# A change to a kernel

A Trainium2 kernel in raw Bass. Each change is traced through the code before it is run; then its result is given, and at the end why.

## The inputs

From the reference program:

~~~python
D_MODEL = 1024
BATCH = 1
SEQ = 256
DEPTH = 2
D_MIX = D_MODEL
MLA_HEADS = 4
MLA_NOPE = 128
MLA_ROPE = 64
MLA_V = 128
Q_LORA = 384
KV_LORA = 256
ROPE_BASE = 10000.0
Q_BLOCK = 128
MLA_W = MLA_HEADS * MLA_V
POOL_WINDOWS = (2, 4, 8, 16)
POOL_GROUPS = 4
POOL_CH = 64
POOL_W = POOL_GROUPS * POOL_CH
M_HEADS = 4
M_HEAD_DIM = 64
M_W = M_HEADS * M_HEAD_DIM
M_CONV = 4
M_CHUNK = 64
D_FF = 2816
FFN_CONV = 3
LN_EPS = 1e-5
RMS_EPS = 1e-6
ALPHA = (2 * DEPTH) ** 0.25
BETA = (8 * DEPTH) ** -0.25
IN_SIZES = (Q_LORA, KV_LORA, MLA_ROPE, POOL_W, M_W, M_W, M_W, M_HEADS, M_HEADS)
D_IN = Q_LORA + KV_LORA + MLA_ROPE + POOL_W + 3 * M_W + 2 * M_HEADS
CHUNK = 64
N_PREV_CHUNKS = 8
BAND = (N_PREV_CHUNKS + 1) * CHUNK
BAND_PAD = N_PREV_CHUNKS * CHUNK
D_CONV = D_MODEL // 2
D_ATT = D_MODEL - D_CONV
D_MIX_2 = D_CONV + D_ATT
HEAD_DIM = 64
N_HEADS = D_ATT // HEAD_DIM
CONV_WIDTH = 31
MAX_REL = 128
N_REL = 2 * MAX_REL + 1
D_IN_COLS = 2 * D_CONV + 3 * D_ATT
N_EXPERTS = 8
def setup_inputs(seed=0):
    out = dict(first_inputs(seed))
    for name, value in second_inputs(seed + 1).items():
        if name != "x":
            out[name + "_2"] = value
    return out
def setup_inputs(seed=0):
    import zlib
    import numpy as np
    out = dict(_drawn_inputs(seed))
    spreads = {}
    factors = {'g_qn': 8.0,
     'g_kvn': 8.0,
     's_pool': 8.0,
     'b_mconv': 8.0,
     'b_i': 8.0,
     'g_mh': 8.0,
     'b_fconv': 4.993,
     'norm_mix_g_2': 8.0,
     'norm_ffn_g_2': 3.49,
     'conv_b_2': 5.883,
     'conv_ln_g_2': 8.0,
     'conv_ln_b_2': 8.0,
     'q_norm_g_2': 8.0,
     'k_norm_g_2': 8.0,
     'moe_b_router_2': 31.698}
    for name, (base, spread) in spreads.items():
        noise = np.random.default_rng([zlib.crc32(name.encode()), seed]).standard_normal(out[name].shape)
        drawn = base * np.exp(spread * noise) if base else spread * noise
        out[name] = __import__('jax').numpy.asarray(drawn.astype(out[name].dtype))
    for name, factor in factors.items():
        out[name] = (out[name] * factor).astype(out[name].dtype)
    return out
~~~

## The kernel

This version passes the check below. Parts that the changes do not touch are left out, as marked.

~~~python
from contextlib import ExitStack
import concourse.bass as bass
import numpy as np
from concourse import mybir
F32 = mybir.dt.float32
F32R = mybir.dt.float32r
I32 = mybir.dt.int32
U32 = mybir.dt.uint32
ALU = mybir.AluOpType
ACT = mybir.ActivationFunctionType
AX_X = mybir.AxisListType.X
S = 256
# ... lines 13 to 16 left out
NJ = FF // 128
# ... lines 18 to 52 left out
    def up(self, *names):
        self.n += 1
        for name in names:
            self.value[name] = self.n
        return self.sem, 1
# ... lines 58 to 80 left out
    def wait_ge(self, sem, value):
        if value > self.seen.get(sem.name, 0):
            self.seen[sem.name] = value
            self.eng.wait_ge(sem, value)
class Norm:
    def __init__(self, name, src, kt, about, eps, ready, before, direct=2, sq="ACT"):
        self.name, self.src, self.kt, self.about, self.eps = name, src, kt, about, eps
        self.ready, self.before, self.direct, self.sq = ready, before, direct, sq
def build(nc, t, dense=False):
    with ExitStack() as ctx:
# ... lines 91 to 98 left out
        XC = sb("XC", [128, 8, S])
        SQ = sb("SQ", [128, 8, S])
        assert nc.sbuf_base == hT_at + 4 * 3 * 2048
        RS = sb("RS", [128, 3, S])
        RSTD = sb("RSTD", [128, 3, S])
# ... lines 104 to 121 left out
        small = sb("small", [128, 128])
# ... lines 123 to 144 left out
        PS = [ctx.enter_context(nc.psum_tensor(f"bank{i}", [128, 512], F32)) for i in range(8)]
# ... lines 146 to 153 left out
        p_w, p_norm, p_lstm, p_mla, p_mod, p_att, p_rout = (
            Signal(sem(n)) for n in ("weights_used", "norm_sums", "lstm_products", "mla_products", "mod_sums",
                                     "att_products", "route_products"))
        a_hi, a_norm, a_proj, a_lstm, a_mla, a_mix, a_ffn, a_mod, a_att, a_rout = (
            Signal(sem(n)) for n in ("weights_hi", "norm_act", "proj_out", "lstm_act", "mla_act", "mix_hi", "ffn_act",
                                     "mod_act", "att_act", "route_act"))
        v_lo, v_norm, v_proj, v_lstm, v_mla, v_mix, v_res, v_ffn, v_mod, v_tap, v_att, v_rout, v_win = (
# ... lines 161 to 173 left out
        def C(name):
            o, w = CST[name]
            return cst[:, o:o + w]
# ... lines 177 to 179 left out
        ident, ones = C("ident"), C("ones")
# ... lines 181 to 197 left out
        def bc(ap, n):
            return ap.unsqueeze(1).broadcast_to([128, n, S])
# ... lines 200 to 257 left out
        at = 0
# ... lines 259 to 290 left out
        QP, _, KR = ar.get(2, S), ar.get(2, S), ar.get(2, S)
# ... lines 292 to 322 left out
        rest = ar.get((AREN - ar.at) // 128, 128)
# ... lines 324 to 327 left out
        QT = flat(XC[:, :, :]).rearrange("p (i c) -> p i c", i=4)
        SQT = flat(SQ[:, :, :]).rearrange("p (i c) -> p i c", i=4)
        ssum, sdev, sinv = (st2[:, 96 + 16 * i:112 + 16 * i] for i in range(3))
        ar = Arena()
        HN = ar.get(2, 1024)
        HNH, HNL = over("hnh", 0, 2, 1024), flat(HL[:, :, :]).rearrange("p (i c) -> p i c", i=2)
        SELT = over("selt", ar.at, NE, S)
# ... lines 335 to 337 left out
        YSH = over("ysh", ar.at, 1024)
        ar.get(1024)
        sv = small[:, :]
        lg, mx8 = sv[:, 0:16].rearrange("p (i e) -> p i e", i=2), sv[:, 16:32].rearrange("p (i e) -> p i e", i=2)
        ixf, dif, ex = sv[:, 32:36].rearrange("p (i e) -> p i e", i=2), sv[:, 36:38], sv[:, 38:40]
        w0, w1, wden = sv[:, 40:42], sv[:, 42:44], sv[:, 44:46]
        msk, cmb = sv[:, 48:64].rearrange("p (i e) -> p i e", i=2), sv[:, 64:80].rearrange("p (i e) -> p i e", i=2)
        pos, oh = sv[:, 80:96].rearrange("p (i e) -> p i e", i=2), sv[:, 96:104]
        cmx, oh1 = sv[:, 104:105], sv[:, 112:120]
        wsl = sv[:, 16:24]
# ... lines 348 to 353 stand in the diff
            return lambda k: v_res("out", l, k)
        def after_down(l):
            return lambda k: v_res("down", l, k)
        N = {}
        N["ln0"] = Norm("ln0", xT, 8, True, "eps5", x_in, None)
        N["ln1", 0] = Norm(("ln1", 0), xT, 8, True, "eps5", after_out(0), "ln0")
        N["ln2", 0] = Norm(("ln2", 0), xT, 8, True, "eps5", after_down(0), ("ln1", 0))
        N["ln1", 1] = Norm(("ln1", 1), xT, 8, True, "eps5", after_out(1), ("ln2", 0))
        N["ln2", 1] = Norm(("ln2", 1), xT, 8, True, "eps5", after_down(1), ("ln1", 1))
        N["rms0", 0] = Norm(("rms0", 0), xT, 8, False, "eps6", lambda k: a_norm(("ln2", 1), "dst", k), ("ln2", 1), direct=8,
                            sq="DVE")
        N["cln", 0] = Norm(("cln", 0), CA, 4, True, "eps6", lambda k: conv_made(0, k), ("rms0", 0), direct=4)
        N["rms1", 0] = Norm(("rms1", 0), xT, 8, False, "eps6", lambda k: v_res("out2", 0, k), ("cln", 0))
        N["rms0", 1] = Norm(("rms0", 1), xT, 8, False, "eps6", lambda k: v_res("down2", k), ("rms1", 0))
        N["cln", 1] = Norm(("cln", 1), CA, 4, True, "eps6", lambda k: conv_made(1, k), ("rms0", 1), direct=4)
        N["rms1", 1] = Norm(("rms1", 1), xT, 8, False, "eps6", lambda k: v_res("out2", 1, k), ("cln", 1))
        def out_done(l, k):
            return (v_norm, ("ln1", l), "xc", k) if k else (v_res, "out", l, k)
        def down_done(l, k):
            return (v_norm, ("ln2", l), "xc", k) if k else (v_res, "down", l, k)
        def conv_made(l, m):
            return a_att("conv", l, m) if m >= 2 else v_tap("conv", l, m)
        def squared(s, k):
            return v_norm(s.name, "sq", k) if s.sq == "DVE" else a_norm(s.name, "sq", k)
        def ready_h(s, k):
            return v_norm(s, "hl", k)
        IN = {0: "ln0", 1: ("ln2", 0)}
        BANK = {}
        def pe_program(pe):
            freed, held, at = [[] for _ in range(8)], set(), [0]
            def take(*name, until):
                while at[0] % 8 in held:
                    at[0] += 1
                i = at[0] % 8
                at[0] += 1
                for signal, *end in freed[i]:
                    pe.wait_ge(*signal(*end))
                freed[i] = until
                BANK[name] = i
                return PS[i]
            def mm(out, lhsT, rhs, start, stop):
                return pe.matmul(out, lhsT, rhs, start=start, stop=stop, skip_group_check=True)
# ... lines 396 to 403 left out
            def whole_h(k):
                return a_norm(made[0], "dst", k)
            def norm_tile(s, k):
                if s.about and k == 0:
                    b = take(s.name, "pilot", until=[(v_norm, s.name, "xc", s.kt - 1)])
                    held.add(BANK[s.name, "pilot"])
                    pe.wait_ge(s_cst, 16)
                    pe.wait_ge(*s.ready(0))
                    mm(b[:, 0:S], C("i128"), s.src[:, 0, :], True, True).then_inc(*p_norm.up((s.name, "pilot")))
            def busy(n, *name):
                b = take("busy", *name, until=[])
# ... lines 415 to 446 stand in the diff
                w = raw_tile(n)
                pe.wait_ge(*ARRIVED[n])
                for k in range(8):
                    pe.wait_ge(*whole_h(k))
                    for m in range(2):
                        tm = mm(b[:, S * m:S * m + S], w[:, k, 128 * m:128 * m + 128], hT[:, k, :], k + m == 0, k == 7)
                tm.then_inc(*p_w.up(("raw", n), (*key, 0), (*key, 1)))
            def pair(key, src, until):
                n = CH[key]
                b = take(*key, until=until)
                for m in range(2):
                    w = half(n, m)
                    for k in range(8):
                        pe.wait_ge(*ready_h(src, k))
                        tm = mm3(b[:, S * m:S * m + S], [x[:, k, :] for x in w], H(k), k == 0, k == 7)
                    tm.then_inc(*p_w.up(("half", n, m), (*key, m)))
            def pair_by_tiles(key, src, until):
# ... lines 464 to 466 left out
                for m in range(2):
                    w = half(n, m)
                    for k in range(8):
                        pe.wait_ge(*ready_h(src, k))
# ... lines 471 to 501 left out
            def modulation():
                for _ in range(11):
                    yield
                for l in range(DEPTH):
                    for g in range(6):
                        b = take("mod", l, g, until=[(v_mod, "mod", l, g)])
                        pe.wait_ge(*v_mod("acc", 8 * (6 * l + g) + 7))
# ... lines 509 to 520 left out
            for l in range(DEPTH):
                src = IN[l]
# ... lines 523 to 525 left out
                def sums(name, squares, ks, until):
# ... lines 527 to 622 left out
                for h in range(4):
                    b = take("selh", l, h, until=[(v_lstm, "ex1", l, h)])
                    pe.wait_ge(*v_lstm("M", l))
                    mm(b[:, 0:S], C("selh")[:, 128 * h:128 * h + 128], xT[:, 7, :], True, True).then_inc(*p_lstm.up(("selh", l, h)))
# ... lines 627 to 680 left out
                for p in range(2):
                    for i in range(2):
                        tm = pe.transpose(b[:, S * p + 128 * i:S * p + 128 * i + 128], CV[:, i, 128 * p:128 * p + 128], ident)
# ... lines 684 to 692 left out
                norm_finish(N["ln1", l])
                for j in range(NJ):
                    if j == 0:
                        pair_whole(("w_up", l, 0), [(v_ffn, "gated", "w_down", l, 0)])
                    else:
                        pair(("w_up", l, j), ("ln1", l), [(v_ffn, "gated", "w_down", l, j)])
                    next(mod)
                for m in range(8):
# ... lines 701 to 707 stand in the diff
                pair_whole(("w_in2", l, 0), [(v_att, "z", l, 0)])
                for c in range(1, 3):
                    pair(("w_in2", l, c), src, [(v_att, "z", l, c)])
                def rows_of(x, bb, cs=range(2)):
                    for c in cs:
                        n = CH["w_in2", l, 4 + 2 * x + c]
                        for h_ in range(2):
# ... lines 715 to 721 left out
                def turned(x):
                    for i in range(2):
                        b = take("qkT", l, x, i, until=[(a_att, "qk", l, x, i)])
                        pe.wait_ge(*v_att("unit", l, x, i))
                        for c in range(4):
                            tm = pe.transpose(b[:, 128 * c:128 * c + 128], QT[:, 2 * x + i, 128 * c:128 * c + 128], ident)
# ... lines 728 to 766 left out
                for h in range(8):
                    b = take("pT2", l, h, until=[(a_att, "pt", l, h)])
                    for x, (u, p) in enumerate((at_of(UNITS2, S2, h, 0), at_of(UNITS2, S2, h, 1), at_of(UNITS2, S2, h, 1))):
                        pe.wait_ge(*v_att("divided", l, u))
                        lo = 128 * (x == 2)
                        tm = pe.transpose(b[:, 128 * x:128 * x + 128], p[:, lo:lo + 128], ident)
# ... lines 773 to 775 left out
                for k in range(4):
                    norm_tile(N["cln", l], k)
# ... lines 778 to 789 left out
                bout = take("w_out2", l, 0, until=[(v_res, "out2", l, 1)])
                turn = [0]
                def half_out(m, ks):
                    w = half(n0, m)
                    for k in ks:
                        pe.wait_ge(*v_mix("mix2", l, k))
                        tm = mm3(bout[:, S * m:S * m + S], [x[:, k, :] for x in w], H(k), m == 0 and k == 4, k == 3)
                    return tm
# ... lines 798 to 804 stand in the diff
                    single(("w_out2", l, c), lambda k: v_mix("mix2", l, k), lambda m: [(v_res, "out2", l, 2 * c + m)])
                norm_finish(N["rms1", l])
                if l == 1:
                    break
                for j in range(NJ):
                    if j == 0:
                        pair_whole(("ffn_gu", 0), [(v_ffn, "gated", "ffn_down", 0)])
# ... lines 812 to 825 left out
            for i in range(2):
                for g in range(2):
                    b = take("hn", i, g, until=[(v_rout, "hnl", i, g)])
                    for k in range(4):
                        tm = pe.transpose(b[:, 128 * k:128 * k + 128], hT[:, 4 * g + k, 128 * i:128 * i + 128], ident)
# ... lines 831 to 844 left out
        def act_split(a, n, used=p_w, made=a_hi, halves=range(2)):
            a.wait_ge(*ARRIVED[n])
            for i in halves:
                hi, _, part, before = HALVES[n, i]
                if before is not None:
                    a.wait_ge(*used("half", *before))
                a.activation(hi, part, ACT.Copy).then_inc(*made.up(("hi", n, i)))
        def act_program(a):
            def split(n, halves=range(2)):
                act_split(a, n, halves=halves)
            def ahead(n):
                m = n + 1 + (n + 1 in WHOLE)
                if n not in WHOLE and m <= first_moe and chunks[m][3] is not None:
                    split(m)
            def two_ahead(n):
                if n + 2 not in WHOLE and n + 2 < first_moe and chunks[n + 2][3] is not None:
                    split(n + 2)
            def norm_tile(s, k):
                if k == s.kt - 1:
                    a.wait_ge(s_cst, 16)
                    a.activation(small[:, 127:128], C("eps5"), ACT.Sqrt)
                if s.sq == "ACT":
                    src = XC if s.about else s.src
                    a.wait_ge(*(v_norm(s.name, "xc", k) if s.about else s.ready(k)))
# ... lines 869 to 883 stand in the diff
                for k in range(8):
                    a.wait_ge(*v_norm(s.name, "nrm", k))
                    a.activation(dst[:, k, :], XC[:, k, :], ACT.Identity, bias=bias(k), scale=gain(k)).then_inc(
                        *a_norm.up((s.name, "dst", k)))
                if not then:
                    for k in range(0, 8, 2):
                        a.wait_ge(*a_norm(s.name, "dst", k + 1))
                        a.activation(HH[:, k:k + 2, :], dst[:, k:k + 2, :], ACT.Copy).then_inc(
                            *a_norm.up((s.name, "hh", k), (s.name, "hh", k + 1)))
            def proj(name, dst, b, func=ACT.Copy, scale=1.0):
                a.activation(dst, b, func, scale=scale).then_inc(*a_proj.up(name))
            def hi_of_mix(k, src, name):
                a.activation(HH[:, k, :], src, ACT.Copy).then_inc(*a_mix.up(name))
# ... lines 897 to 904 left out
            for l in range(DEPTH):
# ... lines 906 to 923 left out
                a.activation(dev4[:, 0:2], PS[BANK["q_sums", l]][:, 0:2], ACT.Sqrt, bias=C("eps6"), scale=1.0 / 384).then_inc(
                    *a_mla.up(("dev_q", l)))
                a.wait_ge(*p_mla("kv_sums", l))
                a.activation(dev4[:, 2:4], PS[BANK["kv_sums", l]][:, 0:2], ACT.Sqrt, bias=C("eps6"), scale=1.0 / 256).then_inc(
# ... lines 928 to 941 left out
                a.activation(ee, ee, ACT.Ln, bias=1.0).then_inc(*a_lstm.up(("ee", l)))
# ... lines 943 to 955 left out
                def soften(us):
                    for u in us:
# ... lines 958 to 960 left out
                        for i in range(nh):
                            a.activation(s3[:, i, :], s3[:, i, :], ACT.Exp, bias=st[:, 16 * u + 4 + i:16 * u + 5 + i],
                                         scale=1.0, accum_out=st[:, 16 * u + 8 + i:16 * u + 9 + i]).then_inc(
                                *a_mla.up(("exp", l, u, i)))
                soften((0, 1))
                for x, dst in enumerate((QM, KM)):
                    a.wait_ge(*p_lstm("qk", l, x))
                    a.activation(dst[:, :, :], two(PS[BANK["qk", l, x]][:, :]), ACT.Copy,
                                 scale=1.0 if x == 0 else 0.125).then_inc(*a_lstm.up(("qk", l, x)))
# ... lines 970 to 973 left out
                a.activation(floor, b[:, 8:16], ACT.Exp, scale=-1.0).then_inc(*a_lstm.up(("floor", l)))
# ... lines 975 to 979 left out
                for h in range(4):
                    a.wait_ge(*v_lstm("ex0", l, h))
                    a.activation(EX[:, h, 0:S], EX[:, h, 0:S], ACT.Exp, bias=acol[:, h:h + 1], scale=-1.0).then_inc(
                        *a_lstm.up(("ex0", l, h)))
                    a.wait_ge(*v_lstm("ex1", l, h))
                    a.activation(EX[:, h, S:384], EX[:, h, S:384], ACT.Exp, bias=acol[:, 4 + h:5 + h], scale=-1.0).then_inc(
# ... lines 986 to 1003 left out
                a.activation(HM2, HM, ACT.Square).then_inc(*a_lstm.up(("hm2", l)))
# ... lines 1005 to 1009 left out
                a.activation(hdev, tot, ACT.Sqrt, bias=C("eps5"), scale=1.0 / 64).then_inc(*a_lstm.up(("hdev", l)))
# ... lines 1011 to 1026 left out
                for j in range(NJ):
# ... lines 1028 to 1032 left out
                    a.activation(gc, b[:, S:512], ACT.Identity, bias=W(f"b_fconv{l}", j),
                                 scale=W(f"w_fconv{l}", 2 * NJ + j)).then_inc(*a_ffn.up(("tap", l, j)))
# ... lines 1035 to 1046 left out
                        norm_tile(N["ln2", l], k)
# ... lines 1048 to 1052 left out
            def rms_modulated(which, l):
# ... lines 1054 to 1056 left out
                a.wait_ge(*v_norm(s.name, "amod"))
                affine(s, hT, lambda k: amod[:, which, k:k + 1], lambda k: modT[:, l, sh + k:sh + k + 1],
                       then=(which, l) == (1, 1))
            for l in range(DEPTH):
# ... lines 1061 to 1068 left out
                def diagonals(m, lo, hi):
# ... lines 1070 to 1072 left out
                    for s in range(lo, hi):
                        a.activation(DG[m][s], ident, ACT.Copy, scale=W(f"conv_w{l}", 31 * m + 30 - s)).then_inc(
                            *a_att.up(("diag", l, m, s)))
                def convolved(m):
                    a.wait_ge(*p_att("taps", l, m))
                    a.activation(CA[:, m, :], PS[BANK["taps", l, m]][:, 0:S], ACT.Identity, bias=W(f"conv_b{l}", m)).then_inc(
                        *a_att.up(("conv", l, m)))
                def squares(x):
                    for i in range(2):
                        a.wait_ge(*p_w("rows", l, x, i, 1, 1))
                        a.activation(SQT[:, 2 * x + i, :], PS[BANK["rows", l, x, i]][:, :], ACT.Square).then_inc(
                            *a_att.up(("sq", l, x, i)))
                def unit_heads(x):
                    a.wait_ge(*v_att("ssum", l, x))
                    a.activation(sdev, ssum, ACT.Sqrt, bias=C("eps6"), scale=1.0 / 64).then_inc(*a_att.up(("sdev", l, x)))
                def turned(x):
                    for i in range(2):
                        a.wait_ge(*p_att("qkT", l, x, i))
                        a.activation(QK[x][:, :, 128 * i:128 * i + 128],
                                     PS[BANK["qkT", l, x, i]][:, :].rearrange("p (c s) -> p c s", c=4), ACT.Copy,
                                     scale=W(f"{'qk'[x]}n_g{l}")).then_inc(*a_att.up(("qk", l, x, i)))
# ... lines 1094 to 1133 left out
                    norm_tile(N["cln", l], k)
# ... lines 1135 to 1139 left out
                for j in range(2):
                    for m in (2 * j, 2 * j + 1):
                        a.wait_ge(*v_norm(s.name, "nrm", m))
                        a.activation(XC[:, m, :], XC[:, m, :], ACT.Silu, bias=W(f"cln_b{l}", m),
                                     scale=W(f"cln_g{l}", m)).then_inc(*a_norm.up((s.name, "silu", m)))
                        a.wait_ge(*a_norm(s.name, "silu", m))
# ... lines 1146 to 1183 left out
        def select(v, e):
            v.wait_ge(*v_rout("pos"))
            v.wait_ge(*a_norm(("rms1", 1), "dst", 7))
            for i in range(2):
                v.tensor_scalar(PSEL[:, i, e, :], iota, pos[:, i, e:e + 1], None, ALU.is_equal).then_inc(*r_vec.up(("select", e)))
        def dve_split(v, n, made=a_hi, done=v_lo, halves=range(2)):
            for i in halves:
                hi, lo, part, _ = HALVES[n, i]
                v.wait_ge(*made("hi", n, i))
                v.tensor_tensor(lo, part, hi.bitcast(F32), ALU.subtract).then_inc(*done.up(("lo", n, i)))
        def dve_program(v):
# ... lines 1195 to 1203 left out
            def norm_add(s, i, k):
                x = SQ if i else XC if s.about else s.src
                if k == 1:
                    if s.before is not None:
                        v.wait_ge(*p_norm(s.before, "sums"))
                    v.wait_ge(*(squared(s, 0) if i else v_norm(s.name, "xc", 0)))
                else:
                    v.wait_ge(*v_norm(s.name, "acc", i, k - 1))
                v.wait_ge(*(squared(s, k) if i else v_norm(s.name, "xc", k)))
                v.tensor_tensor(RSTD[:, 1 + i, :], x[:, 0, :] if k == 1 else RSTD[:, 1 + i, :], x[:, k, :], ALU.add).then_inc(
                    *v_norm.up((s.name, "acc", i, k)))
            def less_pilot(s, k):
                if k:
                    v.wait_ge(*p_norm(s.name, "pilot"))
                    v.scalar_tensor_tensor(xT[:, k, :], hT[:, k, :], ALPHA, PS[BANK[s.name, "pilot"]][:, 0:S], ALU.mult,
                                           ALU.subtract).then_inc(*v_norm.up((s.name, "pre", k)))
            def residual(s, k, b, done, name):
                v.wait_ge(*done)
                if k:
                    v.wait_ge(*v_norm(s.name, "pre", k))
                    v.tensor_tensor(XC[:, k, :], xT[:, k, :], b, ALU.add).then_inc(*v_norm.up((s.name, "xc", k)))
                else:
                    v.scalar_tensor_tensor(xT[:, 0, :], hT[:, 0, :], ALPHA, b, ALU.mult, ALU.add).then_inc(*v_res.up(name))
            def norm_tile(s, k, made=False):
                src = s.src
                if not made:
                    v.wait_ge(*s.ready(k))
                if s.about and not made:
                    v.wait_ge(*p_norm(s.name, "pilot"))
                    v.tensor_tensor(XC[:, k, :], src[:, k, :], PS[BANK[s.name, "pilot"]][:, 0:S], ALU.subtract).then_inc(
                        *v_norm.up((s.name, "xc", k)))
                if s.sq == "DVE":
                    v.tensor_tensor(SQ[:, k, :], src[:, k, :], src[:, k, :], ALU.mult).then_inc(*v_norm.up((s.name, "sq", k)))
                lim = s.kt - s.direct
                if s.about and 0 < k < lim:
                    norm_add(s, 0, k)
                if 1 < k <= lim and k - 1 < lim:
                    norm_add(s, 1, k - 1)
            def diagonal(cols2, out):
                return v.tensor_tensor(two(out), ident.unsqueeze(1).broadcast_to([128, 2, 128]),
                                       cols2.unsqueeze(2).broadcast_to([128, 2, 128]), ALU.mult)
            def norm_finish(s):
                js = [(2 * j, 2 * j + 2) for j in range(s.kt // 2)]
                src = s.src
                b = PS[BANK[s.name, "sums"]]
                def centred(j):
                    lo, hi = js[j]
                    v.wait_ge(*p_norm(s.name, "mean"))
                    v.scalar_tensor_tensor(XC[:, lo:hi, :], bc(PS[BANK[s.name, "mean"]][:, 0:S], 2), -1.0 / s.kt, XC[:, lo:hi, :], ALU.mult,
# ... lines 1253 to 1266 stand in the diff
                            centred(j)
# ... lines 1268 to 1274 stand in the diff
                    v.wait_ge(*a_norm(s.name, "hh", k + 1))
                    v.tensor_tensor(HL[:, k:k + 2, :], hT[:, k:k + 2, :], HH[:, k:k + 2, :].bitcast(F32), ALU.subtract).then_inc(
                        *v_norm.up((s.name, "hl", k), (s.name, "hl", k + 1)))
            def modulation():
                def add(l, g):
                    v.wait_ge(*p_mod("mod", l, g))
                    v.wait_ge(s_vec, 16)
# ... lines 1282 to 1284 left out
                for n in range(96):
                    k, at = n % 8, side_acc[n // 8 % 2]
                    v.wait_ge(s_side[n % 2], 16 * (n // 2 + 1))
                    if k == 0:
# ... lines 1289 to 1291 left out
                        v.tensor_scalar(at, side_in[n % 2], cact[:, 0:1], None, ALU.mult).then_inc(*v_mod.up(("acc", n)))
                    else:
                        v.wait_ge(*v_mod("acc", n - 1))
                        v.scalar_tensor_tensor(at, side_in[n % 2], cact[:, k:k + 1], at, ALU.mult, ALU.add).then_inc(
                            *v_mod.up(("acc", n)))
# ... lines 1297 to 1304 left out
            def low_of_mix(k, src, name):
                v.wait_ge(*a_mix(*name))
                v.tensor_tensor(HL[:, k, :], src, HH[:, k, :].bitcast(F32), ALU.subtract).then_inc(*v_mix.up(name))
            def rotated(l, b, dst, key, before):
# ... lines 1309 to 1312 left out
                v.tensor_tensor(t53, two(b[:, :]), bc(C("cos"), 2), ALU.mult).then_inc(*v_proj.up(("cos", l, key)))
                v.tensor_tensor(t54, two(b[:, :]), bc(C("sin"), 2), ALU.mult).then_inc(*v_proj.up(("rot", l, key)))
                v.wait_ge(*v_proj("rot", l, key))
                v.tensor_tensor(dst[:, 0, :], T5[:, 0, 0:S], T5[:, 1, S:512], ALU.subtract).then_inc(*v_proj.up(("rot0", l, key)))
                v.tensor_tensor(dst[:, 1, :], T5[:, 0, S:512], T5[:, 1, 0:S], ALU.add).then_inc(*v_proj.up(("rotated", l, key)))
            def softmax(l, u, S_u, b, nh, scale, bias, stat, products, made, exps):
# ... lines 1319 to 1321 left out
                v.scalar_tensor_tensor(s3, b[:, :].rearrange("p (h k) -> p h k", h=nh), scale, bias, ALU.mult, ALU.add).then_inc(
# ... lines 1323 to 1327 left out
                def divide():
                    v.wait_ge(*exps("exp", l, u, nh - 1))
                    v.reciprocal(ri, sm).then_inc(*made.up(("ri", l, u)))
                    v.wait_ge(*made("ri", l, u))
                    v.tensor_tensor(s3, s3, ri.unsqueeze(2).broadcast_to([128, nh, 512 // nh]), ALU.mult).then_inc(
# ... lines 1333 to 1340 left out
            for l in range(DEPTH):
# ... lines 1342 to 1345 left out
                v.reciprocal(inv4[:, 0:2], dev4[:, 0:2]).then_inc(*v_mla.up(("inv_q", l)))
                v.wait_ge(*v_mla("inv_q", l))
                diagonal(inv4[:, 0:2], RS[:, 1, :]).then_inc(*v_mla.up(("diag", l, 0)))
                v.wait_ge(*a_mla("dev_kv", l))
                v.reciprocal(inv4[:, 2:4], dev4[:, 2:4]).then_inc(*v_mla.up(("inv_kv", l)))
                v.wait_ge(*v_mla("inv_kv", l))
                diagonal(inv4[:, 2:4], RS[:, 2, :]).then_inc(*v_mla.up(("diag", l, 1)))
# ... lines 1353 to 1360 left out
                if l == 0:
                    v.reduce_sum(rowh, ident.rearrange("p (h r) -> p h r", h=4), AX_X).then_inc(*v_mla.up(("rowh",)))
                v.wait_ge(*v_mla("rowh"))
                v.wait_ge(*v_proj("rotated", l, "kr"))
                for i in range(2):
                    v.tensor_tensor(BD[i], KR[:, i, :].unsqueeze(1).broadcast_to([128, 4, S]),
                                    rowh.unsqueeze(2).broadcast_to([128, 4, S]), ALU.mult).then_inc(*v_mla.up(("bd", l)))
# ... lines 1368 to 1381 left out
                v.scalar_tensor_tensor(lf, fp, 0.0, ee, ALU.min, ALU.subtract).then_inc(*v_lstm.up(("lf", l)))
                v.wait_ge(*v_lstm("lf", l))
                v.tensor_tensor_scan(Bc, ones[0:4, 0:1].broadcast_to([4, S]), lf, 0.0, ALU.mult, ALU.add).then_inc(
                    *v_lstm.up(("B", l)))
                v.wait_ge(*v_lstm("B", l))
                v.tensor_tensor(aa, li, Bc, ALU.subtract).then_inc(*v_lstm.up(("a", l)))
# ... lines 1388 to 1413 left out
                v.tensor_tensor(P1[:, :, 16:272], P1[:, :, 16:272], XP[:, :, 16:272], ALU.subtract).then_inc(*v_win.up(("py", l)))
# ... lines 1415 to 1453 left out
                v.reciprocal(den, rden).then_inc(*v_lstm.up(("rden", l)))
# ... lines 1455 to 1464 left out
                v.tensor_tensor(HM, HM, each(tot), ALU.subtract).then_inc(*v_lstm.up(("centred", l)))
# ... lines 1466 to 1468 left out
                v.reciprocal(hinv, hdev).then_inc(*v_lstm.up(("hinv", l)))
# ... lines 1470 to 1495 left out
                def gated(key, bank, j):
# ... lines 1497 to 1500 left out
                    v.tensor_tensor(MIDL[:, j, :], gc, MIDH[:, j, :].bitcast(F32), ALU.subtract).then_inc(
# ... lines 1502 to 1523 left out
                        norm_tile(N["ln2", l], k, k > 0)
# ... lines 1525 to 1545 left out
            for l in range(DEPTH):
                rms_modulated(0, l)
                gates_done = set()
                def taps(*tiles):
                    at = [0] * len(tiles)
# ... lines 1551 to 1578 left out
                def unit_heads(x):
# ... lines 1580 to 1585 left out
                    v.reciprocal(sinv, sdev).then_inc(*v_att.up(("sinv", l, x)))
                    v.wait_ge(*v_att("sinv", l, x))
                    for i in range(2):
                        v.tensor_tensor(QT[:, 2 * x + i, :].rearrange("p (h d) -> p h d", h=8),
                                        PS[BANK["rows", l, x, i]][:, :].rearrange("p (h d) -> p h d", h=8),
                                        sinv[:, 8 * i:8 * i + 8].unsqueeze(2).broadcast_to([128, 8, 64]), ALU.mult).then_inc(
# ... lines 1592 to 1622 left out
                    norm_tile(N["cln", l], m)
# ... lines 1624 to 1661 left out
            def low_of_rows(i):
                for g in range(2):
                    h = slice(512 * g, 512 * g + 512)
                    v.wait_ge(*a_rout("hn", i, g))
                    v.tensor_tensor(HNL[:, i, h], PS[BANK["hn", i, g]][:, :], HNH[:, i, h].bitcast(F32), ALU.subtract).then_inc(
                        *v_rout.up(("hnl", i, g)))
            v.wait_ge(*p_w("router",))
            v.tensor_tensor(lg, PS[BANK["router",]][:, 0:16].rearrange("p (i e) -> p i e", i=2),
                            W("brout", 0, 8).unsqueeze(1).broadcast_to([128, 2, 8]), ALU.add).then_inc(*v_rout.up(("lg",)))
# ... lines 1671 to 1675 left out
            v.tensor_tensor(dif, mx8[:, :, 1], mx8[:, :, 0], ALU.subtract).then_inc(*v_rout.up(("dif",)))
# ... lines 1677 to 1681 left out
            v.reciprocal(w0, wden).then_inc(*v_rout.up(("w0",)))
# ... lines 1683 to 1712 left out
        def pool_program(g):
            g.wait_ge(s_cst, 16)
            for l in range(DEPTH):
                g.wait_ge(*ready_h(IN[l], 7))
                for p in (XV[:, :, :, 64:65], XP[:, :, 0:16], P1[:, :, 0:16], P2[:, :, 0:16], P3[:, :, 0:16]):
                    g.memset(p, 1.0 if p is not None and len(p.shape) == 4 else 0.0).then_inc(*g_pad.up(("pads", l)))
            for l in range(DEPTH):
                for k in range(8):
                    g.wait_ge(*(a_norm(("ln2", 1), "dst", k) if l == 0 else v_res("down2", k)))
                g.dma_start(S2, t["bias2"][l].rearrange("p (u c) -> p u c", u=6)).then_inc(s_bias[l], 16)
        def sp_program(sp):
            for s, lo in ((s_x, 0), (s_x2, 4)):
                sp.dma_start(xT[:, lo:lo + 4, :], t["xT"][:, lo:lo + 4, :]).then_inc(s, 16)
            def modulation():
                for n in range(96):
                    if n >= 2:
                        sp.wait_ge(*v_mod("acc", n - 2))
# ... lines 1730 to 1741 left out
            for n, (_, src, (a, b), _) in enumerate(chunks):
# ... lines 1743 to 1754 left out
                sp.dma_start(raw_tile(n), src.rearrange("p (a b) -> p a b", a=a)).then_inc(s_slot[slot_of(n)], 16)
# ... lines 1756 to 1761 left out
        def stage(n):
            at = first_moe + 6 * n - (2 if n > 0 else 0)
# ... lines 1764 to 1768 left out
        def pe_routed(pe, tail):
            misc = [0, [list(tail[6]), list(tail[7])]]
            tail = list(tail)
            def take(*name, until):
                i = misc[0] % 2
                misc[0] += 1
                for signal, *end in misc[1][i]:
                    pe.wait_ge(*signal(*end))
                misc[1][i] = until
                BANK[name] = 6 + i
                return PS[6 + i]
            def mm(out, lhsT, rhs, start, stop):
                return pe.matmul(out, lhsT, rhs, start=start, stop=stop, skip_group_check=True)
# ... lines 1782 to 1788 left out
            def gather(p, g, x, bank=None):
# ... lines 1790 to 1792 left out
                else:
                    for signal, *end in tail[bank]:
                        pe.wait_ge(*signal(*end))
# ... lines 1796 to 1800 left out
                for k in range(2):
                    for i in range(2):
                        at = 128 * (2 * g + k)
# ... lines 1804 to 1812 left out
            def hidden(n, kind):
                e = seq[n][0]
                i = 2 * (n % 2) + (kind == "up")
                for signal, *end in ([(r_vec, "hs", n - 2)] if n >= 2 else tail[i]):
                    pe.wait_ge(*signal(*end))
# ... lines 1818 to 1840 left out
            def down(n):
                e, f = seq[n]
                if f == 0:
                    for signal, *end in ([(r_vec, "ysl", e - 1, 0), (r_vec, "ysl", e - 1, 1)] if e > 0 else tail[4] + tail[5]):
                        pe.wait_ge(*signal(*end))
# ... lines 1846 to 1936 left out
        def dve_routed(v):
# ... lines 1938 to 1963 left out
            for n in steps:
# ... lines 1965 to 1968 left out
                if n > 0:
                    hi, lo = (flat(x[(n - 1) % 2][:, :, :]) for x in (HSH, HSL))
                    v.wait_ge(*r_hi("hst", n - 1))
                    v.tensor_tensor(lo, PS[BANK["turn", n - 1]][:, :], hi.bitcast(F32), ALU.subtract).then_inc(
# ... lines 1973 to 1993 left out
                if n > 0:
# ... lines 1995 to 1997 left out
                    if f == END:
# ... lines 1999 to 2001 left out
                        for h in range(2):
                            v.wait_ge(*r_act("ysh", e, h))
                            c = slice(512 * h, 512 * h + 512)
                            v.tensor_tensor(YSL[:, c], PS[4 + h][:, :], YSH[:, c].bitcast(F32), ALU.subtract).then_inc(
# ... lines 2006 to 2010 left out
        def pe_everywhere(pe, tail):
# ... lines 2012 to 2018 left out
            def until(ends):
                for signal, *end in ends:
                    pe.wait_ge(*signal(*end))
# ... lines 2022 to 2062 left out
        def act_everywhere(a):
# ... lines 2064 to 2066 left out
            a.wait_ge(*a_norm(("rms1", 1), "dst", 7))
# ... lines 2068 to 2090 left out
        def dve_everywhere(v):
# ... lines 2092 to 2095 left out
            for k in range(0, 8, 2):
                v.wait_ge(*d_hi("hh", k))
                v.tensor_tensor(HL[:, k:k + 2, :], hT[:, k:k + 2, :], HH[:, k:k + 2, :].bitcast(F32), ALU.subtract).then_inc(
                    *d_vec.up(("hl",)))
            for n in steps:
                if n < len(seq):
# ... lines 2102 to 2104 left out
                    for i in range(2):
# ... lines 2106 to 2110 left out
                        v.tensor_tensor(lo, PS[i][:, :], hi.bitcast(F32), ALU.subtract).then_inc(*d_vec.up(("ht", n, i)))
                if n > 0:
# ... lines 2113 to 2115 left out
                    if f == END:
                        for i in range(2):
                            for h in range(2):
                                dst, src = HN[:, i, 512 * h:512 * h + 512], PS[4 + 2 * i + h][:, :]
                                v.wait_ge(*d_w("down", n - 1))
                                if e == 0:
                                    v.wait_ge(*a_rout("hn", i, h))
                                    v.tensor_scalar(dst, src, cmb[:, i, e:e + 1], None, ALU.mult).then_inc(
                                        *d_vec.up(("acc", e, i, h)))
                                else:
                                    v.wait_ge(*d_vec("acc", e - 1, i, h))
                                    v.scalar_tensor_tensor(dst, src, cmb[:, i, e:e + 1], dst, ALU.mult, ALU.add).then_inc(
# ... lines 2128 to 2179 left out
def constants():
# ... lines 2181 to 2192 left out
    inv = (np.float32(1.0) / (np.float32(10000.0) ** (np.arange(0, 64, 2, dtype=f) / np.float32(64)))).astype(f)
# ... lines 2194 to 2211 left out
def cols(a):
# ... lines 2213 to 2268 left out
    up = x["w_up"].reshape(DEPTH, D, 2, NJ, 128).transpose(0, 1, 3, 2, 4).reshape(DEPTH, D, 2 * FF)
# ... lines 2270 to 2321 left out
~~~

## The check

Each version is built for the chip and then run in the instruction-level simulator with its race detector on. The run must end, and the outputs must be finite and agree with the reference within bounds. A version can fail by a data race, a semaphore race, a deadlock, NaN or inf, wrong values, a read of memory that it has not written, or a refusal by the build. The simulator fills memory that was never written with NaN and refuses most reads of bytes that still belong to an earlier tile.

## Change 1, to the kernel above

~~~diff
--- before.py
+++ after.py
@@ -348,6 +348,7 @@
         iota = C("iota")
         HTP = [[flat(x[i][:, :, :]).rearrange("p (i k s) -> p i k s", i=2, k=4) for x in (XGH, XGL)] for i in range(2)]
         var, dev, inv = small[:, 120:122], small[:, 122:124], small[:, 124:126]
+        mean1, mean2 = small[:, 116:118], small[:, 118:120]
         def x_in(k):
             return s_x2 if k >= 4 else s_x, 16
         def after_out(l):
@@ -415,32 +416,43 @@
                 pe.wait_ge(s_cst, 16)
                 for _ in range(n):
                     mm(b[:, 0:S], C("i128"), cst[:, 0:S], True, True)
-            def norm_finish(s, pause=lambda: None, end=6):
+            def norm_finish(s, pause=lambda: None, end=(2, 2)):
                 made[0] = s.name
-                banks = [take(s.name, "mean", until=[(v_norm, s.name, "cen", s.kt // 2 - 1)])] if s.about else [None]
-                banks.append(take(s.name, "sums", until=[(v_norm, s.name, "var")] if s.about else [(a_norm, s.name, "dev")]))
+                mean = take(s.name, "mean", until=[(v_norm, s.name, "cen", s.kt // 2 - 1)]) if s.about else None
+                cols = take(s.name, "sums", until=[(v_norm, s.name, "var")] if s.about else [(a_norm, s.name, "dev")])
                 if s.about:
                     held.discard(BANK[s.name, "pilot"])
                 lim = s.kt - s.direct
                 tiles = ([None] if lim > 0 else []) + list(range(lim, s.kt))
                 pe.wait_ge(s_cst, 16)
+                def columns(at, src, k, start):
+                    for i in range(2):
+                        tm = mm(cols[:, at + i:at + i + 1], src[:, 128 * i:128 * i + 128], C("i128")[:, 0:1], start and i == 0,
+                                k == tiles[-1])
+                    return tm
                 for k in tiles:
-                    for i in range(2):
-                        if i == 0 and not s.about:
-                            continue
-                        if k is None:
-                            pe.wait_ge(*v_norm(s.name, "acc", i, lim - 1))
-                            src = RSTD[:, 1 + i, :]
-                        else:
-                            pe.wait_ge(*(squared(s, k) if i else v_norm(s.name, "xc", k)))
-                            src = (SQ if i else XC)[:, k, :]
-                        tm = mm(banks[i][:, 0:S], C("i128"), src, k == tiles[0], k == tiles[-1])
+                    if s.about:
+                        pe.wait_ge(*(v_norm(s.name, "acc", 0, lim - 1) if k is None else v_norm(s.name, "xc", k)))
+                        src = RSTD[:, 1, :] if k is None else XC[:, k, :]
+                        columns(2, src, k, k == tiles[0])
+                        tm = mm(mean[:, 0:S], C("i128"), src, k == tiles[0], k == tiles[-1])
                         if k == tiles[-1]:
-                            tm.then_inc(*p_norm.up((s.name, "sums" if i else "mean")))
+                            tm.then_inc(*p_norm.up((s.name, "mean")))
+                    pe.wait_ge(*(v_norm(s.name, "acc", 1, lim - 1) if k is None else squared(s, k)))
+                    tm = columns(0, RSTD[:, 2, :] if k is None else SQ[:, k, :], k, k == tiles[0] and not s.about)
+                    if k == tiles[-1]:
+                        tm.then_inc(*p_norm.up((s.name, "sums")))
                 pause()
+                if end[0]:
+                    busy(end[0], s.name, 0)
+                b = take(s.name, "rstd", until=[(v_norm, s.name, "nrm", s.kt - 1)])
+                pe.wait_ge(*v_norm(s.name, "inv"))
+                for i in range(2):
+                    tm = mm(b[:, 128 * i:128 * i + 128], inv[:, i:i + 1].broadcast_to([128, 128]), ident, i == 0, i == 1)
+                tm.then_inc(*p_norm.up((s.name, "rstd")))
                 pause()
-                if end:
-                    busy(end, s.name)
+                if end[1]:
+                    busy(end[1], s.name, 1)
             def pair_whole(key, until):
                 n = CH[key]
                 b = take(*key, until=until)
@@ -701,7 +713,7 @@
                     downs(("w_down", l), m, [down_done(l, m)], lambda: next(mod) if m < 7 else None)
                     for k in () if m == 0 else (0, 1) if m == 1 else (m,):
                         norm_tile(N["ln2", l], k)
-                norm_finish(N["ln2", l], end=6 if l == 0 else 14)
+                norm_finish(N["ln2", l], end=(2, 2 if l == 0 else 10))
             for l in range(DEPTH):
                 norm_finish(N["rms0", l])
                 src = ("rms0", l)
@@ -798,7 +810,7 @@
                 def out_some():
                     half_out(turn[0], range(4, 8))
                     turn[0] += 1
-                norm_finish(N["cln", l], out_some, end=0)
+                norm_finish(N["cln", l], out_some, end=(0, 0))
                 for m in range(2):
                     half_out(m, range(4)).then_inc(*p_w.up(("half", n0, m), ("w_out2", l, 0, m)))
                 for c in range(1, 4):
@@ -869,15 +881,12 @@
                     a.activation(SQ[:, k, :], src[:, k, :], ACT.Square).then_inc(*a_norm.up((s.name, "sq", k)))
             def norm_dev(s):
                 a.wait_ge(s_cst, 16)
-                b = PS[BANK[s.name, "sums"]]
                 if s.about:
-                    a.wait_ge(*p_norm(s.name, "mean"))
-                    a.activation(RS[:, 0, :], PS[BANK[s.name, "mean"]][:, 0:S], ACT.Square, scale=1.0 / s.kt).then_inc(*a_norm.up((s.name, "mean2")))
                     a.wait_ge(*v_norm(s.name, "var"))
-                    a.activation(RSTD[:, 0, :], RSTD[:, 0, :], ACT.Sqrt, bias=C(s.eps)).then_inc(*a_norm.up((s.name, "dev")))
+                    a.activation(dev, var, ACT.Sqrt, bias=C(s.eps)).then_inc(*a_norm.up((s.name, "dev")))
                 else:
                     a.wait_ge(*p_norm(s.name, "sums"))
-                    a.activation(RSTD[:, 0, :], b[:, 0:S], ACT.Sqrt, bias=C(s.eps), scale=1.0 / s.kt).then_inc(
+                    a.activation(dev, PS[BANK[s.name, "sums"]][:, 0:2], ACT.Sqrt, bias=C(s.eps), scale=1.0 / s.kt).then_inc(
                         *a_norm.up((s.name, "dev")))
             def affine(s, dst, gain, bias, then=False):
                 a.wait_ge(s_vec, 16)
@@ -1253,14 +1262,21 @@
                                            ALU.add).then_inc(*v_norm.up((s.name, "cen", j)))
                 if s.about:
                     src = XC
+                    v.wait_ge(*p_norm(s.name, "mean"))
+                    v.tensor_copy(mean1, b[:, 2:4]).then_inc(*v_norm.up((s.name, "mean1")))
+                    v.wait_ge(*v_norm(s.name, "mean1"))
+                    v.scalar_tensor_tensor(mean2, mean1, 1.0 / s.kt ** 2, mean1, ALU.mult, ALU.mult).then_inc(
+                        *v_norm.up((s.name, "mean2")))
                     v.wait_ge(*p_norm(s.name, "sums"))
-                    v.wait_ge(*a_norm(s.name, "mean2"))
-                    v.scalar_tensor_tensor(RSTD[:, 0, :], b[:, 0:S], 1.0 / s.kt, RS[:, 0, :], ALU.mult, ALU.subtract).then_inc(
+                    v.wait_ge(*v_norm(s.name, "mean2"))
+                    v.scalar_tensor_tensor(var, b[:, 0:2], 1.0 / s.kt, mean2, ALU.mult, ALU.subtract).then_inc(
                         *v_norm.up((s.name, "var")))
+                v.wait_ge(*a_norm(s.name, "dev"))
+                v.reciprocal(inv, dev).then_inc(*v_norm.up((s.name, "inv")))
+                if s.about:
                     centred(0)
-                v.wait_ge(*a_norm(s.name, "dev"))
-                v.reciprocal(RSTD[:, 0, :], RSTD[:, 0, :]).then_inc(*v_norm.up((s.name, "rstd")))
-                v.wait_ge(*v_norm(s.name, "rstd"))
+                v.wait_ge(*p_norm(s.name, "rstd"))
+                rstd = PS[BANK[s.name, "rstd"]][:, 0:S]
                 for j, (lo, hi) in enumerate(js):
                     if s.about:
                         if j > 0:
@@ -1268,7 +1284,7 @@
                         v.wait_ge(*v_norm(s.name, "cen", j))
                     for ks in ((lo,), (hi - 1,)) if j == 0 else (range(lo, hi),):
                         k = slice(ks[0], ks[-1] + 1)
-                        v.tensor_tensor(XC[:, k, :], src[:, k, :], bc(RSTD[:, 0, :], len(ks)), ALU.mult).then_inc(
+                        v.tensor_tensor(XC[:, k, :], src[:, k, :], bc(rstd, len(ks)), ALU.mult).then_inc(
                             *v_norm.up(*((s.name, "nrm", x) for x in ks)))
             def low_parts(s):
                 for k in range(0, 8, 2):
~~~

### Trace

1. Hunks in order.
 - Setup names `mean1 = small[:, 116:118]` and `mean2 = small[:, 118:120]`.
 - PE `norm_finish`: the token sums become [128,1] columns in the "sums" bank (0:2 squares, 2:4 plain). The "mean" bank keeps its [128,256] broadcast. A new bank "rstd" is taken, and `end` becomes a pair.
 - Two callers change `end`.
 - ACT `norm_dev`: `Sqrt` now works on the [128,2] `var` or on the sums bank columns 0:2. The `mean2` activation goes away.
 - DVE `norm_finish`: `mean1`, `mean2`, `var` and `inv` are small operations, and `nrm` multiplies by the "rstd" PSUM bank.

2. Do the new columns overlap live data? `oh1 = sv[:, 112:120]` covers both new names. The `about` norms end with ("cln",1), and `oh1` belongs to the routing that follows ("rms1",1), which has `about` False and never writes `mean1` or `mean2`. `var`, `dev` and `inv` are 120:126, and the dummy Sqrt writes 127. No overlap in time appears in the printed lines.

3. Is the column arithmetic right? `mm(cols[:, at+i], src[:, 128i:128i+128], C("i128")[:, 0:1])` gives, for token 128i+m, the partition sum times the i128 entry, which is the same reduction as the old `mm(b, C("i128"), src)`. With kt=8, `mean1` holds eight tile means summed. `mean2` is `mean1*mean1/64`, and `var` is sums/8 − mean2. For kt=4 the factors are 1/16 and 1/4. These are the old values laid out by token on partitions.

4. Do the start flags keep the sums? For ("ln1",0), kt=8 and direct=2, so lim=6 and tiles=[None,6,7].
 - At None: `columns(2,…,True)` starts at column 2, which clears the bits of the bank in all four quadrants. Column 3 then finds its bit clear and overwrites.
 - `columns(0,…,False)` finds clear bits on columns 0 and 1 and overwrites.
 - At 6 and 7 all four columns accumulate.
 - For ("rms0",0): lim=0, tiles=0..7. Column 0 at k=0 starts and column 1 overwrites.
 This matches the Trainium skill's PSUM page, where `first_mm` clears the whole bank by quadrants. The mean matmuls use another bank and do not clear these bits.

5. Is the broadcast of the inverse right? lhsT is `inv[:, i:i+1]` repeated 128 times and rhs is `ident`, so out[m,n] = inv[n,i] for every m. Half 0 starts. Half 1 has start False and lands on clear bits. The bank then holds rstd for 256 tokens on all partitions. `nrm` has one PSUM input and one SBUF input, which is legal.

6. Can the new take deadlock? PE takes mean, sums, busy, rstd, which are distinct rotating slots apart from held ones. The rstd wait needs `v_norm inv`, which needs `dev`. That needs `var` (from sums, already issued) or sums directly. DVE produces `inv` before it waits for "rstd". The mean bank's `until`, the last `cen`, comes after "rstd" on DVE, but its slot is not reused by the next three takes. No cycle is seen.

7. Are reused cells ordered? The next norm's `inv` write follows DVE's own wait on `p_norm rstd`, so PE has read the old one. The next `dev` follows sums that PE issues after waiting on the old `inv`, hence after `reciprocal` read `dev`. `var` is rewritten after DVE waited on `a_norm dev`. RSTD rows 1 and 2 are rewritten by `norm_add` after `p_norm(s.before,"sums")`, and the sums increment follows all matmuls reading them. `centred` writes XC after `p_norm mean`, whose matmul follows the columns(2) pair on the in-order PE.

8. Which engine touches the sums bank, and when? Formerly the mean and squares had separate banks, and DVE read `b[:,0:S]` only after `p_norm(...,"sums")`. Now, for an `about` norm, the last trip k=7 on PE is:
 - `columns(2, XC7)`, writing the sums bank;
 - the mean matmul, with `then_inc(*p_norm.up((s.name, "mean")))`;
 - a wait on `squared(s,7)`;
 - `columns(0, SQ7)`, writing sums bank columns 0 and 1, with the "sums" increment on the second.
 DVE meanwhile does `v.wait_ge(*p_norm(s.name, "mean"))` and then `v.tensor_copy(mean1, b[:, 2:4])`, with `b` the sums bank.

9. Does anything keep the copy apart from `columns(0)` of the last tile? PE's wait there is on the square of tile 7, made by ACT in these `about` norms, not on `mean1`. DVE waits for "sums" only after `mean1` and `mean2` are issued. So the read of bytes 8..15 and the PE write of bytes 0..7 of the same bank, on all four quadrants, are unordered in both directions. The square of tile 7 needs only xc 7, the same input as the mean matmul, so it can be ready about when the mean matmul ends.

10. Do disjoint columns save it? The Trainium skill's PSUM page says a TensorE write and a VectorE read on one bank and quadrant at once raise a collision, even at disjoint columns, and asks for semaphores by bank. The bytes read are final, so the values alone would be right. The access is a bank conflict.

11. Remaining readers of that bank: `var` waits on "sums", the last PE write, and ACT's non-about `dev` does likewise. The rstd bank is read only after its final matmul. Both are closed.

12. Weighing: the arithmetic, flags, slots and reuse hold. The one open place is the `mean1` copy against the last squares columns, repeated in every `about` norm, first in "ln0". It would be met as a PSUM bank conflict. The uncertainty is whether the detector judges by bank or by bytes; by bytes nothing else found would fail.

Verdict before the run: it fails with a data race (chance of passing: 35 in 100).

### Result

The version failed with a data race.

~~~text
PsumBankConflict: PSUM bank conflict (core 0): DVE READ(bank3) and the earlier PE WRITE(bank3) both use PSUM bank 3, partitions 0-31, and nothing orders them: the earlier instruction is PE instruction #20 and engine DVE is only synchronized with PE instructions through #18.
Prior Instruction I-1350 :  PE Matmult out=[dt.float32@bank3_set+1:[[512, 128], [1, 1]]] in=[dt.float32@cst_set+256:[[2692, 128], [1, 1]], dt.float32@SQ_set+1920:[[2048, 128], [1, 128]]] start_tensor_calc=False stop_tensor_calc=True tile_size=(128, 128) tile_position=(0, 0)  update:S[norm_sums]++1
Current Instruction I-30254 : DVE TensorCopy wait:S[norm_sums]>=2 out=[dt.float32@small_set+116:[[128, 128], [1, 2]]] in=[dt.float32@bank3_set+2:[[512, 128], [1, 2]]]  update:S[norm_dve]++1
~~~

## Trying a fix

Steps 8 to 10 found it. PE #20 is the second square column of tile 7 (SQ offset 1920 = 7·256 + 128). DVE's TensorCopy waits for norm_sums>=2, the "mean" increment, which covers PE only through #18. The copy has to wait for "sums".

~~~diff
--- before.py
+++ after.py
@@ -1263,10 +1263,9 @@
                 if s.about:
                     src = XC
-                    v.wait_ge(*p_norm(s.name, "mean"))
+                    v.wait_ge(*p_norm(s.name, "sums"))
                     v.tensor_copy(mean1, b[:, 2:4]).then_inc(*v_norm.up((s.name, "mean1")))
                     v.wait_ge(*v_norm(s.name, "mean1"))
                     v.scalar_tensor_tensor(mean2, mean1, 1.0 / s.kt ** 2, mean1, ALU.mult, ALU.mult).then_inc(
                         *v_norm.up((s.name, "mean2")))
-                    v.wait_ge(*p_norm(s.name, "sums"))
                     v.wait_ge(*v_norm(s.name, "mean2"))
                     v.scalar_tensor_tensor(var, b[:, 0:2], 1.0 / s.kt, mean2, ALU.mult, ALU.subtract).then_inc(
~~~

The "sums" increment sits on the last PE write to the sums bank, after the mean matmul, so one wait orders both the copy and the read for `var`. PE needs nothing from `mean1` before that increment, so no cycle arises. The bank is released only at `var`. What remains is a second fault hidden behind the first, in the rstd broadcast, the reused `small` columns or the shifted bank rotation; the trace found none. Chance of passing: 82 in 100.

The patched version passed the check.

The pass confirms that the wait for "sums" removes the reported conflict and that no further fault shows in the simulator; the patched version was not run on a chip. The patch cures the fault: all PE writes to the shared bank now come before the copy. It gives up the overlap of `mean1` and `mean2` with the last square columns. The sentence before the patch that the copy has to wait for "sums" is too strong: PE could instead wait for `mean1` before the last tile's `columns(0)`, which also orders the two (not run). No other printed place needs the same mend.

## Why change 1 failed

TensorE writes and VectorE reads of one PSUM bank and quadrant need an order even at disjoint columns; the message and the Trainium skill's PSUM page give this rule. Before the change the plain sums were only in the "mean" bank, and DVE read the sums bank only after "sums". On a chip an overlap raises `PSUM_COLLISION`, and the reader can get wrong data (not run).

The trace in hindsight. Steps 8 to 10 decided it and hold. One detail is too narrow: the `k=7` of step 8 and the tile 7 of step 9 fit the norms with kt=8, while the "cln" norms have kt=4 and end at k=3; the argument is the same there. The result settles the doubt of step 12: the checker judges by bank, since the copy and the matmul touch different columns. Step 12's guess that "ln0" meets it first is likely, as the wait value is 2, the pilot and the mean; the message names no norm. The patched version passed with the arithmetic, start flags and order of takes of steps 3 to 6 unchanged, which supports them. Step 2 rested partly on left-out routing lines.

To carry over. When results with separate completion signals are packed into one PSUM bank, check each read against every TensorE write to the same bank and quadrants, not only to the columns it reads: the read must wait for the write, or the write for the read.
